# A change to a kernel

A Trainium2 kernel in Tile. Each change is traced through the code before it is run; then its result is given, and at the end why.

## The inputs

From the reference program:

~~~python
D_MODEL = 1024
BATCH = 1
SEQ = 512
DEPTH = 2
CHUNK = 64
MEM_LEN = 256
Q_BLOCK = 128
RMS_EPS = 1e-6
NEG_INF = -1e30
FOX_HEAD_DIM = 64
FOX_HEADS = (D_MODEL // 2) // FOX_HEAD_DIM
DIFF_QK_DIM = 64
DIFF_V_DIM = 2 * DIFF_QK_DIM
DIFF_HEADS = (D_MODEL // 2) // DIFF_V_DIM
ATTN_IN_WIDTH = 3 * FOX_HEADS * FOX_HEAD_DIM + FOX_HEADS + DIFF_HEADS * (4 * DIFF_QK_DIM + DIFF_V_DIM)
MLSTM_HEADS = 4
MLSTM_V_DIM = D_MODEL // MLSTM_HEADS
MLSTM_QK_DIM = MLSTM_V_DIM // 2
MLSTM_CONV = 4
MLSTM_IN_WIDTH = 2 * MLSTM_HEADS * MLSTM_QK_DIM + 2 * MLSTM_HEADS * MLSTM_V_DIM + 2 * MLSTM_HEADS
XATTN_HEADS = 4
XATTN_HEAD_DIM = D_MODEL // XATTN_HEADS
D_FF = 256 * math.ceil(8 * D_MODEL / 3 / 256)
FFN_CONV = 3
N_EVEN = (DEPTH + 1) // 2
N_ODD = DEPTH // 2
kernel_name = "fox_diff_mlstm_convffn_hybrid"
~~~

The reference program's inputs, by name, type and shape:

~~~text
x: float32 [1, 512, 1024]
mem: float32 [1, 256, 1024]
mix_norm: float32 [2, 1024]
xattn_norm: float32 [2, 1024]
mem_norm: float32 [2, 1024]
ffn_norm: float32 [2, 1024]
attn_w_in: float32 [1, 1024, 3080]
attn_fox_bf: float32 [1, 8]
diff_lq1: float32 [1, 64]
diff_lk1: float32 [1, 64]
diff_lq2: float32 [1, 64]
diff_lk2: float32 [1, 64]
diff_subln: float32 [1, 128]
attn_w_out: float32 [1, 1024, 1024]
mlstm_w_in: float32 [1, 1024, 3080]
mlstm_conv_qk: float32 [1, 4, 1024]
mlstm_b_i: float32 [1, 4]
mlstm_b_f: float32 [1, 4]
mlstm_head_norm: float32 [1, 1024]
mlstm_w_out: float32 [1, 1024, 1024]
xattn_wq: float32 [2, 1024, 1024]
xattn_wkv: float32 [2, 1024, 2048]
xattn_wo: float32 [2, 1024, 1024]
ffn_w_up: float32 [2, 1024, 5632]
ffn_conv_w: float32 [2, 3, 5632]
ffn_conv_b: float32 [2, 5632]
ffn_w_down: float32 [2, 2816, 1024]
final_norm: float32 [1024]
~~~

## The kernel

This version passes the check below. Parts that the changes do not touch are left out, as marked.

~~~python
import math
import numpy as np
import concourse.bass as bass
import concourse.tile as tile
from concourse import mybir
from concourse.masks import make_identity
F32 = mybir.dt.float32
F32R = mybir.dt.float32r
I32 = mybir.dt.int32
AF = mybir.ActivationFunctionType
ALU = mybir.AluOpType
AX = mybir.AxisListType
P = 128
SEQ = 512
DM = 1024
KB8 = DM // P
MEM = 256
DFF = 2816
NPAIR = DFF // P
CHUNKS = [(0, 4), (4, 4), (8, 4), (12, 4), (16, 6)]
SEVEN = (4, 5, 6, 7, 8, 9, 10, 11, 12, 13, 14, 15, 17, 18, 19, 20)
# ... lines 22 to 28 stand in the diff
SOFT_PRIO, OGATE_PRIO, V1_PRIO = 5, 18, 31
BIG = 1e30
BANKS = {"s": ("s", 2), "b": ("s", 2), "w": ("w", 2), "t": ("w", 2)}
FOX_Q, FOX_K, FOX_V, FOX_F, DIF_Q, DIF_K, DIF_V = 0, 512, 1024, 1536, 1544, 2056, 2568
VEC = {}
_at = 0
for _name, _n in (
    ("mix", 16), ("xat", 16), ("mem", 16), ("ffn", 16), ("fin", 8),
    ("cw", 2 * 3 * 44), ("cb", 2 * 44), ("mcw", 4 * 8), ("hn", 8), ("sub", 1),
    ("foxb", 1), ("bi", 1), ("bf", 1), ("lam", 256),
):
    VEC[_name] = (_at, _n)
    _at += _n
NVEC = _at
def alternate(ap):
    return ap.rearrange("p (r k) -> p k r", r=2)
def banked(ps):
    return ps.rearrange("p (k r) -> p k r", r=2)
def restored(ps):
    return ps.rearrange("p (k r) -> p r k", r=2)
def folded(ap):
    return ap.rearrange("p (r k) -> p r k", r=2)
class Item:
    def __init__(self, fn, dur, deps, prio, take, free, chain, pre, after, order, load, st):
        self.fn, self.dur, self.deps, self.prio, self.st = fn, dur, list(deps), prio, st
        self.take, self.free, self.chain, self.pre, self.after = take, free, chain, pre, after
        self.order, self.load = [o for o in order if o is not None], load
        self.ready = None
class Plan:
    def __init__(self, prev=None, hold=(), **res):
        self.items = []
        self.t = prev.t if prev else 0.0
        self.eng = dict(prev.eng) if prev else {"A": 0.0, "D": 0.0, "G": 0.0}
        self.res = {k: [0.0] * n for k, n in res.items()}
        self.banks = {b: 0.0 for b in range(4) if b not in hold}
        self.res["acc"] = self.banks.values()
    def add(self, fn, dur=0.0, deps=(), prio=None, take=(), free=(), chain=(), pre=(), after=0.0, order=(), load=(), st=None):
        it = Item(fn, dur, [d for d in deps if d is not None], len(self.items) if prio is None else prio, take, free, chain, pre, after, order, load, st)
        it.n = len(self.items)
        self.items.append(it)
        return it
    def run(self):
        todo = sorted(self.items, key=lambda i: (i.prio, i.n))
        eng, t = self.eng, self.t
        while todo:
            soon, pick = float("inf"), None
            held = set()
            for i in todo:
# ... lines 77 to 79 left out
                if any(len(self.res[r]) < i.take.count(r) for r in i.take):
                    continue
                at = max([i.after] + [d.ready for d in i.deps] + [sorted(self.res[r])[i.take.count(r) - 1] for r in i.take])
# ... lines 83 to 91 left out
            for r in pick.take:
                if r == "acc":
                    b = min(self.banks, key=self.banks.get)
                    del self.banks[b]
                    pick.st.setdefault("banks", []).append(b)
                else:
                    self.res[r].remove(min(self.res[r]))
# ... lines 99 to 113 left out
            for r in pick.free:
                if r == "acc":
                    self.banks[pick.st["banks"].pop(0)] = u
                else:
                    self.res[r].append(u)
# ... lines 119 to 125 left out
        self.take, self.free = take, free
        self.end = None
class Sched:
    def __init__(self, **res):
        self.tasks = []
        self.slots = {r: [0.0] * n for r, n in res.items()}
        self.turn = {r: 0 for r in res}
    def add(self, eng, dur, fn, deps, prio, take=(), free=(), lat=0.25):
        t = Task(eng, dur, fn, deps, prio, take, free, lat)
        t.n = len(self.tasks)
        self.tasks.append(t)
        return t
# ... lines 138 to 142 left out
    def run(self):
# ... lines 144 to 146 left out
        for t in order:
            todo.setdefault(t.eng, []).append(t)
        for t in self.tasks:
            for r, _ in t.take:
                want[r].append(t)
# ... lines 152 to 154 left out
        while any(todo.values()):
# ... lines 156 to 186 left out
            for r, st in t.take:
                want[r].pop(0)
# ... lines 189 to 197 left out
class Builder:
# ... lines 199 to 209 left out
    def til(self, pool, tag, shape=(P, 512), dtype=F32, bufs=None):
        return pool.tile(list(shape), dtype, tag=tag, name=self.nm(tag), bufs=bufs or 2)
# ... lines 212 to 215 left out
        tag, bufs = BANKS[tag]
        return self.til(self.aux, tag, bufs=bufs)
# ... lines 218 to 245 left out
    def p_proj(self, pl, src, xs, evac, chain, deps=(), kdeps=None, edeps=(), prio=None, n=SEQ, nk=KB8, order=None, etake=(), per=2, eorder=(), load=()):
        order = order or list(range(nk))
        st = {}
        last = None
        cuts = list(range(0, nk, per)) + ([nk - 1] if per == 2 and nk > 6 else [])
        for c, e in zip(cuts, cuts[1:] + [nk]):
# ... lines 252 to 260 left out
            d = list(deps) if c == 0 else [last]
# ... lines 262 to 264 left out
            last = pl.add(
                fn, 3 * len(ks) * MM * n / 512, d, prio, take=("acc", "wt") if first else (), free=("wt",) if e == nk else (),
                pre=(("A", 0.12 * nk), ("D", 0.14 * nk)) if first else (), st=st,
            )
        return pl.add(lambda: evac(st["ps"]), 0, [last, *edeps], prio, take=etake, free=("acc",), chain=chain, order=eorder, load=load, st=st)
    def p_proj_tok(self, pl, src, xs, ntok, evac, deps=(), kdeps=None, edeps=(), prio=None, n=512, etake=(), ready=None):
# ... lines 271 to 273 left out
        for k in range(KB8):
# ... lines 275 to 291 left out
            last = pl.add(
                fn, 3 * ntok * MM * n / 512, [*deps, last, *(kdeps or {}).get(k, [])], prio,
                take=(("acc",) * ntok if k == 0 else ()) + (("wt",) if first else ()),
                free=("wt",) if k % per == per - 1 else (), pre=(("A", 0.95), ("D", 1.14)) if first else (), st=st,
            )
        return [
            pl.add(
                lambda t=t: evac(t, st["ps"][t][:, :n]), 0, [last, *edeps], prio, take=etake if t == 0 else (), free=("acc",),
                chain=(("A", 0.1 + 0.4 * n / 512), ("D", 0.07 + 0.6 * n / 512)), st=st,
# ... lines 301 to 303 left out
    def p_norm(self, pl, state, n, done, scale, eps, fin, deps=(), prio=None, after=0.0):
# ... lines 305 to 309 left out
        a = pl.add(one, 0.9 * n / 512, deps, prio, take=("s",), free=("s",), chain=(("D", 0.1), ("G", 1.05)), after=after)
        b = pl.add(lambda: st.update(d=self.diag_cols(st["r"], n)), 0, [a], prio, chain=(("D", 0.2 + 1.2 * n / 512),))
        return pl.add(two, 0.43 * n / 512, [b], prio, take=("s",), free=("s",), chain=(("A", 0.5),))
    def p_row_norm(self, pl, state, scale, eps, to, fin, deps=(), prio=None, fdeps=(), chain=()):
# ... lines 314 to 321 left out
        def spread():
            st["rb"] = self.row_spread(st["d"], to)
        a = pl.add(parts, 0, deps, prio, chain=(("A", 0.52), ("D", 0.6)))
        a = pl.add(sums, 0.43, [a], prio, take=("s",), free=("s",), chain=(("A", 0.5),))
        a = pl.add(turned, 0, [a], prio, chain=(("-", ROW_DMA),))
        a = pl.add(lambda: st.update(d=self.row_root(st["z"])), 0, [a], prio, chain=(("G", 1.05), ("-", ROW_DMA)))
        a = pl.add(spread, 0, [a], prio, chain=(("-", SPREAD_DMA),))
# ... lines 329 to 354 left out
    def x_norm(self, pl, prio=0, after=0.0, deps=()):
        def fin(r, rb):
            self.r, self.rb = r, rb
        return self.p_norm(pl, self.state, SEQ, (self.sp, "rb", 1), 1.0 / DM, EPS, fin, deps, prio, after)
    def rb_to(self):
        return self.sp, "rb", (P, SEQ), F32, 1
    def x_row_norm(self, pl, prio=0, deps=()):
# ... lines 362 to 366 left out
    def p_out(self, pl, src, mixed, kdeps, gain, gi, order, prio, reload=False, order0=None):
        state = {}
        done = []
        for m in range(KB8):
# ... lines 371 to 373 left out
            done.append(
                pl.add(lambda m=m: self.xprep(m, gain, gi, state), 0, [e], prio + m, chain=(("A", 0.52), ("D", 0.66), ("A", 0.52)), order=[order0])
# ... lines 376 to 395 left out
    def diag_cols(self, r, n):
# ... lines 397 to 403 left out
        for part in (rh, rl):
# ... lines 405 to 411 left out
            out.append(dg[:, :nt, :].rearrange("p a b -> p (a b)"))
        return out
    def spread_cols(self, diags, n, pool, tag, bufs=2):
# ... lines 415 to 420 left out
    def first_squares(self, k, st):
# ... lines 422 to 426 left out
        if k in (1, 4):
            st["t"] = self.til(self.mp, "pt", (P, 1536), bufs=3)
# ... lines 429 to 490 left out
    def p_gate(self, pl, weights, w, evac, kdeps=None, edeps=(), prio=0):
# ... lines 492 to 502 left out
        return pl.add(lambda: evac(st["ps"]), 0, [last, *edeps], prio, free=("w",), chain=(("A", 0.5), ("D", 0.6), ("D", 0.6), ("D", 0.4)))
# ... lines 504 to 512 left out
    def log_sigmoid_sum(self, z, h, pool, ta, tb, tc, na=2):
        nc = self.nc
        g = lambda tag: self.til(pool, tag, (P, SEQ), bufs={"num": 4, ta: na}.get(tag, 2))[:h, :]
        e, w, l = g(ta), g(ta), g(tb)
# ... lines 517 to 527 left out
    def spread_row(self, rows, c, tile):
        self.nc.sync.dma_start(tile[:], rows[c : c + 1, :].to_broadcast([P, SEQ]))
    def q_parts(self, ps):
        nc, mp = self.nc, self.mp
        tq = self.til(mp, "tmp")
        nc.vector.scalar_tensor_tensor(out=folded(tq[:]), in0=restored(ps[:]), scalar=-0.125, in1=folded(self.rb[:]), op0=ALU.mult, op1=ALU.mult)
        out = []
        for s in range(2):
            a, b = slice(64 * s, 64 * s + 64), slice(64 - 64 * s, 128 - 64 * s)
            qa = self.til(mp, f"qa{s}", dtype=F32R, bufs=2)
            nc.scalar.copy(qa[a, :], tq[a, :])
            self.sub(qa[b, :], tq[a, :], qa[a, :])
            out.append(qa)
        return out
    def k_parts(self, ps, par):
        nc, mp = self.nc, self.mp
        tk = self.til(mp, "tmp")
        nc.vector.tensor_tensor(out=folded(tk[:]), in0=restored(ps[:]), in1=folded(self.rb[:]), op=ALU.mult)
        out = []
        for s in range(2):
            a, b = slice(64 * s, 64 * s + 64), slice(64 - 64 * s, 128 - 64 * s)
            ka = self.til(mp, f"ka{s}", dtype=F32R, bufs=2)
            kb = self.kbt[s][par]
            nc.scalar.copy(ka[a, :], tk[a, :])
            nc.scalar.copy(ka[b, :], tk[a, :])
            self.sub(kb[a, :], tk[a, :], ka[a, :])
            out.append((ka, kb))
        return out
    def p_qk(self, pl, dq, dk, par, kdeps, edeps, prio):
        st = {}
        q = self.p_proj(
            pl, dq, self.xs, lambda ps: st.update(q=self.q_parts(ps)), (("D", 0.66), ("A", 0.52), ("D", 0.6), ("D", 0.6)), load=(("A", 0.52),),
            kdeps=kdeps, edeps=edeps, prio=prio, etake=("qk",),
        )
        k = self.p_proj(
            pl, dk, self.xs, lambda ps: st.update(k=self.k_parts(ps, par)), (("D", 0.6), ("A", 0.52), ("D", 0.6), ("D", 0.6)), load=(("A", 1.56),),
            kdeps=kdeps, edeps=edeps, prio=prio, eorder=[q],
        )
        return st, [q, k]
    def p_soft(self, pl, st, s, i, bias, deps, prio):
        nc, mp = self.nc, self.mp
        n = P * (i + 1)
        nn = max(n, 256)
        res = {}
        def score():
            qa, (ka, kb) = st["q"][s], st["k"][s]
            ps = self.bank("s")
            b = bias()
# ... lines 576 to 583 stand in the diff
            nc.vector.tensor_tensor_reduce(
                out=to, in0=got, in1=b, scale=1.0, scalar=3.0e38, op0=ALU.add, op1=ALU.min, accum_out=sm[:, 0:1]
            )
        def expo():
            e, sm = res["e"], res["sm"]
            nc.scalar.activation(e[:, :n], e[:, :n], AF.Exp, scale=-1.0, bias=sm[:, 0:1], accum_out=sm[:, 1:2])
            nc.vector.reciprocal(out=sm[:, 2:3], in_=sm[:, 1:2])
        a = pl.add(score, 2 * MM * nn / 512, deps, prio, take=("s", "e"), free=("s",), chain=(("D", 0.07 + 0.54 * n / 512),))
        b = pl.add(expo, 0, [a], prio, chain=(("A", 0.3 + 0.4 * n / 512), ("D", 0.08)))
        return res, a, b
    def p_turn(self, pl, res, i, pt, deps, prio):
        n = (i + 1) / 4
        return pl.add(
            lambda: self.turn(res["e"], i, pt["t"]), 0.43 * n, deps, prio, take=("w",), free=("w", "e"), chain=(("A", 0.1 + 0.4 * n),) if i % 2 else (("D", 0.07 + 0.54 * n),)
# ... lines 598 to 603 stand in the diff
        n = min(i + 1, 3)
        copy = nc.scalar.copy if i % 2 else nc.vector.tensor_copy
        copy(pt[:].rearrange("p (a b) -> p a b", b=512)[:, :n, i * P : (i + 1) * P], ps[:, : n * P].rearrange("p (a b) -> p a b", b=P))
        if i == 3:
            nc.vector.tensor_copy(pt[:, 1024:1152], ps[:, 384:512])
    def weigh(self, v, cols, pt):
        ps = self.bank("w")
        for j in range(4):
            at = 1024 if j == 3 else 640 * j
            self.nc.tensor.matmul(ps[:, j * P : 512], v[j][:, cols], pt[:, at : at + 512 - j * P], start=(j == 0), stop=(j == 3))
        return ps
    def p_values(self, pl, src, edeps, prio, kdeps=None, ready=None):
        out = [None] * 4
        def evac(t, ps):
            out[t] = self.til(self.mp, "v", bufs=8)
            self.nc.scalar.activation(out[t][:], ps, AF.Identity, scale=self.r[:, t : t + 1])
        return out, self.p_proj_tok(pl, src, self.xs, 4, evac, edeps=edeps, prio=prio, kdeps=kdeps, etake=("v",), ready=ready)
    def lam(self):
        nc = self.nc
        a0 = VEC["lam"][0]
        lp = self.til(self.mp, "tmp")[:, :P].rearrange("p (a b) -> p a b", a=2)
        lv = self.vec[:, a0 : a0 + 256].rearrange("p (a b c) -> p a b c", a=2, b=2)
        nc.vector.tensor_tensor(out=lp, in0=lv[:, :, 0, :], in1=lv[:, :, 1, :], op=ALU.mult)
        le = self.til(self.sp, "le", (P, 2), bufs=1)
        nc.vector.tensor_reduce(out=le[:], in_=lp, axis=AX.X, op=ALU.add)
        ly = self.til(self.sp, "ly", (P, 2), bufs=1)
        ln = self.til(self.sp, "ln", (P, 2), bufs=1)
        nc.scalar.activation(ly[:], le[:], AF.Exp)
        nc.scalar.activation(ln[:], ly[:], AF.Ln)
        nc.vector.tensor_tensor(out=ln[:], in0=le[:], in1=ln[:], op=ALU.subtract)
        nc.vector.tensor_scalar(out=ln[:], in0=ln[:], scalar1=1e-4, scalar2=-1e-4, op0=ALU.min, op1=ALU.max)
        nc.vector.scalar_tensor_tensor(out=le[:], in0=ln[:], scalar=1.0, in1=ly[:], op0=ALU.add, op1=ALU.mult)
        self.nlam = self.til(self.sp, "nlam", (P, 1), bufs=1)
        nc.vector.tensor_scalar(out=self.nlam[:], in0=le[:, 1:2], scalar1=le[:, 0:1], scalar2=-0.2, op0=ALU.subtract, op1=ALU.add)
    def mix0(self):
        nc, t, tc = self.nc, self.t, self.tc
        with tc.tile_pool(name="mix0", bufs=1, reuse_waits="tile") as mp:
            self.mp = mp
            self.kbt = [[mp.tile([P, 512], F32R, name=f"kb{s}{i}") for i in range(2)] for s in range(2)]
# ... lines 643 to 659 stand in the diff
            for k in range(KB8):
                nc.sync.dma_start(self.x[k][:], t["x"][k])
                if k < 2:
                    nc.sync.dma_start(vw[0][:, halves[k]], t["dv"][0][:, halves[k]])
                if k == 4:
                    self.load_vec()
            xk, sq, last, vd, sums = {}, {}, None, [], []
            for k in range(KB8):
                def gained(k=k):
                    self.xh[k] = self.til(self.xp, f"xh{k}", dtype=F32R, bufs=1)
                    self.xl[k] = self.til(self.xp, f"xl{k}", dtype=F32R, bufs=1)
                    self.gained(k, self.x[k][:], self.col("mix", k), self.xh[k][:], self.xl[k][:])
                at = X_AT + X_STEP * (k + min(k, 2))
                xk[k] = [pl.add(gained, 0, (), 0, chain=(("A", 0.61), ("D", 0.66)), after=at)]
                c = (("A", 0.52), ("D", 0.6)) if k else (("A", 0.52),)
                last = pl.add(lambda k=k: self.first_squares(k, sq), 0, (), 0, chain=c, after=at, order=[last])
                sums.append(last)
                if k < 2:
                    def part(k=k):
                        self.split(vw[1][:, halves[k]], vw[2][:, halves[k]], vw[0][:, halves[k]])
                    vd.append(pl.add(part, 0, (), 0, chain=(("A", 0.5), ("D", 0.6)), after=at + X_STEP))
            for k in range(2):
                xk[k].append(vd[k])
            last = pl.add(lambda: self.first_sums(sq), 0.86, sums, 0.5, take=("s",))
            def inverse():
                self.r = self.rsqrt(sq["ps"], 4, 1.0 / DM, EPS)
            def diag():
                sq["d"] = self.diag_cols(self.r, SEQ)
            def spread():
                self.rb = self.spread_cols(sq["d"], SEQ, self.sp, "rb", 1)
            norm = pl.add(inverse, 0, [last], 0.5, free=("s",), chain=(("D", 0.1), ("G", 1.05)))
            norm = pl.add(diag, 0, [norm], 0.5, chain=(("D", 1.4),))
            norm = pl.add(spread, 0.43, [norm], 0.5, take=("s",), free=("s",), chain=(("A", 0.5),))
            rows = {}
            def gates(ps):
                z = rows["z"] = self.til(self.memp, "mem", bufs=8)[:8, :]
                self.gate_rows(z, ps, 0, 32, 8, "foxb")
                self.lam()
# ... lines 698 to 709 stand in the diff
                p = 10 + 10 * h
                if h == 0:
                    v, ve = self.p_values(pl, t["dv"], [norm], p - 1, xk, vw[1:])
                st, qk = self.p_qk(pl, t["dq"][h], t["dk"][h], h % 2, xk, [norm], p)
                pt = {}
                got = pl.add(lambda pt=pt: pt.update(t=self.til(mp, "pt", (P, 1536), bufs=3)), 0, qk, p + SOFT_PRIO, take=("pt",))
                ss, ts = [], []
                for i in range(4):
                    n = P * (i + 1)
                    bias = lambda n=n: dmask[:, 512 - n : 512]
                    r1, a1, b1 = self.p_soft(pl, st, 0, i, bias, qk, p + SOFT_PRIO)
                    r2, a2, b2 = self.p_soft(pl, st, 1, i, bias, qk, p + SOFT_PRIO)
                    def both(r1=r1, r2=r2, n=n):
                        e1, s1, e2, s2 = r1["e"], r1["sm"], r2["e"], r2["sm"]
# ... lines 724 to 729 stand in the diff
                pl.add(lambda: None, 0, ss, p + SOFT_PRIO, free=("qk",))
                sq, o = {}, {}
                def weigh(h=h, pt=pt, sq=sq, o=o, v=v):
                    ps = self.weigh(v, slice(h * P, h * P + P), pt["t"])
                    o["o"] = self.til(mp, "ta", bufs=NTA)
                    sq["sq"] = self.til(mp, "tb")
                    nc.scalar.copy(o["o"][:], ps[:])
                    nc.scalar.activation(sq["sq"][:], o["o"][:], AF.Square)
                w = pl.add(weigh, 2.14, ts + ve, p + SOFT_PRIO, take=("w", "ta"), free=("w", "pt"), chain=(("A", 0.5),))
                used.append(w)
                if h == 3:
                    pl.add(lambda: None, 0, used, p + SOFT_PRIO, free=("v",))
                w = pl.add(lambda: None, 0, [w], p + SOFT_PRIO, chain=(("A", 0.52),))
                def scaled(rb, h=h, o=o):
                    q = o["o"]
                    nc.vector.scalar_tensor_tensor(out=q[:], in0=q[:], scalar=sub8, in1=rb[:], op0=ALU.mult, op1=ALU.mult)
                    self.split(mh[4 + h][:], ml[4 + h][:], q[:])
                f = self.p_row_norm(pl, sq, 1.0 / P, EPS, (mp, "hrb", (P, SEQ), F32, 1), scaled, [w], p + SOFT_PRIO, chain=(("D", 0.66),))
                kd[4 + h] = [pl.add(lambda: None, 0, [f], p + SOFT_PRIO, free=("ta",), chain=(("A", 0.52), ("D", 0.6)))]
            for p_ in range(4):
                p = 50 + 10 * p_
                if p_ == 0:
                    v, ve = self.p_values(pl, t["fv"], [norm], p - 1, xk)
                    used = []
                st, qk = self.p_qk(pl, t["fq"][p_], t["fk"][p_], p_ % 2, xk, [norm], p)
                ss = []
                kd[p_] = []
                items = []
                for s in range(2):
                    h = 2 * p_ + s
# ... lines 760 to 768 stand in the diff
                    n = P * (i + 1)
                    for h, s, pt, fb, b, got, ts in items:
                        def bias(i=i, n=n, fb=fb):
                            fm = self.til(mp, "tb")
                            nc.gpsimd.affine_select(
                                out=fm[:, :n], in_=fb["b"][:, :n], pattern=[[-1, n]], compare_op=ALU.is_ge, fill=BIG, base=i * P, channel_multiplier=1
                            )
                            return fm[:, :n]
                        r1, a1, b1 = self.p_soft(pl, st, s, i, bias, qk + [b], p + SOFT_PRIO)
                        def norm1(r1=r1, n=n):
                            e, sm = r1["e"], r1["sm"]
                            nc.vector.tensor_scalar(out=e[:, :n], in0=e[:, :n], scalar1=sm[:, 2:3], scalar2=None, op0=ALU.mult)
# ... lines 781 to 787 stand in the diff
                        at = 1024 if j == 3 else 640 * j
                        for s in range(2):
                            c = p_ * P + 64 * s
                            nc.tensor.matmul(
                                ps[64 * s : 64 * s + 64, j * P : 512], v[j][:, c : c + 64], pts[s]["t"][:, at : at + 512 - j * P],
                                start=(j == 0), stop=(j == 3), tile_position=(0, 64 * s),
                            )
                    if mh[p_] is None:
                        mh[p_], ml[p_] = (self.til(mp, ("ka", "qa")[p_ - 2] + i, dtype=F32R) for i in "01")
                    self.split(mh[p_][:], ml[p_][:], ps[:])
                ts = [d for i in items for d in i[6]]
                kd[p_].append(
                    pl.add(weigh, 2.4, ts + ve, p + SOFT_PRIO, take=("w",), free=("w", "pt", "pt"), chain=(("A", 0.5), ("D", 0.6)))
                )
                used += kd[p_]
                if p_ == 3:
                    pl.add(lambda: None, 0, used, p + SOFT_PRIO, free=("v",))
            self.p_memory(pl, 0, MEM_AT[0], MEM_STEP[0], [g])
            self.p_fill(pl, 0, FILL_AT[0], FILL_PRIO, FILLS)
            self.p_out(pl, t["wo0"], lambda: (mh, ml), kd, "xat", 0, [4, 5, 6, 7, 0, 1, 2, 3], 100, True, self.memnorm)
            pl.run()
            self.plan = pl
    def p_memory(self, pl, layer, at, step, order=()):
        nc, mp = self.nc, self.memp
        state, self.mem = {}, []
        if layer == 0:
            self.memr = self.sp.tile([P, 2], F32, name="memr")
        self.pad(mp, 224)
        raws = {}
        def load(c):
            raws[c] = self.til(self.wp, "raw", (P, 1024), bufs=3)
            nc.sync.dma_start(raws[c][:], self.t["mem"][c])
        last = None
        for c in range(2):
            last = pl.add(lambda c=c: load(c), 0, (), 0, after=at + step * c - 10.0, order=[*order, last])
        done = {}
        for k in range(KB8):
            def prep(k=k):
                both = self.til(mp, "mem", (P, 2, MEM), F32R, bufs=8)
                self.mem.append((both[:, 0, :], both[:, 1, :]))
                hi, lo = self.mem[k]
                raw = raws[k // 4][:, k % 4 * MEM : k % 4 * MEM + MEM]
                if layer == 0:
                    self.squares(k, raw, MEM, state)
                self.gained(k, raw, self.col("mem", layer * 8 + k), hi, lo)
            done[k] = [pl.add(prep, 0, (), 0, after=at + step * (k // 4) + (k % 4) * 0.7, order=[last], chain=(("A", 0.71), ("D", 0.4)), load=(("D", 0.4),) if layer == 0 else ())]
        def fin(r, rb):
            nc.vector.tensor_copy(self.memr[:], r)
# ... lines 836 to 842 left out
        if layer:
            self.memnorm = pl.add(again, 0, done[7], 1, chain=(("-", SPREAD_DMA),))
# ... lines 845 to 848 left out
    def p_fill(self, pl, layer, after, prio, blocks):
        self.fills = []
        for b in range(blocks):
            st = {}
            last = None
            for m in (2 * b, 2 * b + 1):
                for k in range(0, KB8, 4):
# ... lines 856 to 866 left out
                    last = pl.add(
                        fn, 6 * MM, [*(self.memdone[7] if first else ()), last], prio, after=after,
                        take=("wt",) + (("acc",) if m % 2 == 0 else ()) if first else (), free=() if first else ("wt",),
                        pre=(("A", 0.95), ("D", 1.14)) if first else (), st=st,
                    )
            self.fills.append(st)
    def xattn(self, layer):
        nc, t, tc = self.nc, self.t, self.tc
        with tc.tile_pool(name=f"xa{layer}", bufs=1, reuse_waits="tile") as mp:
            self.mp = mp
            pl = Plan(self.plan, [st["banks"][0] for st in self.fills], s=2, w=2, e=4, q=2, pt=2, wt=3)
# ... lines 878 to 887 left out
            for h in range(4):
                p = 10 + 10 * h
                ke = []
                for m in (2 * h, 2 * h + 1):
# ... lines 892 to 895 left out
                    kc = (("D", 0.34), ("A", 0.34), ("D", 0.34))
                    if m < 2 * len(self.fills):
                        st = self.fills[m // 2]
                        ke.append(
# ... lines 900 to 905 left out
                    ke.append(
# ... lines 907 to 912 left out
                for d in range(2):
# ... lines 914 to 918 left out
                    qe.append(
                        self.p_proj(
                            pl, t["xq"][layer, 2 * h + d], self.xs, query, (("D", 0.66), ("A", 0.52), ("D", 0.6)), kdeps=self.xdone, edeps=[norm], prio=p, eorder=list(qe),
# ... lines 922 to 933 left out
                got = pl.add(ptget, 0, qe, p + 5, take=("pt",))
                ss, ts = [], []
                for i in range(4):
                    res = {}
                    sl = slice(i * P, (i + 1) * P)
                    def score(h=h, qs=qs, res=res, sl=sl):
# ... lines 940 to 943 left out
                        e = res["e"] = self.til(mp, "xe", (P, MEM), bufs=4)
                        sm = res["sm"] = self.til(self.sp, "sm", (P, 4), bufs=12)
                        nc.vector.tensor_reduce(out=sm[:, 0:1], in_=sp[:, :MEM], axis=AX.X, op=ALU.max, negate=True)
                        nc.scalar.activation(folded(e[:]), restored(sp[:, :MEM]), AF.Exp, bias=sm[:, 0:1], accum_out=sm[:, 1:2])
                    def scaled(res=res):
                        e, sm = res["e"], res["sm"]
                        nc.vector.reciprocal(out=sm[:, 2:3], in_=sm[:, 1:2])
                        nc.vector.tensor_scalar(out=e[:], in0=e[:], scalar1=sm[:, 2:3], scalar2=None, op0=ALU.mult)
                    def turn(res=res, sl=sl, pts=pts):
                        tp = self.bank("t")
                        for j in range(2):
                            nc.tensor.transpose(tp[:, j * P : (j + 1) * P], res["e"][:, j * P : (j + 1) * P], self.ident[:])
                        self.split(pts["h"][:, :, sl], pts["l"][:, :, sl], tp[:, :MEM].rearrange("p (a b) -> p a b", b=P))
                    a = pl.add(score, 3 * MM, ke + qe, p + 5, take=("s", "e"), free=("s",), chain=(("D", 0.35), ("A", 0.5)))
                    b = pl.add(scaled, 0, [a], p + 5, chain=(("D", 0.35),))
                    ss.append(a)
                    ts.append(pl.add(turn, 0.22, [b, got], p + 5, take=("w",), free=("w", "e"), chain=(("A", 0.3), ("D", 0.35))))
                pl.add(lambda: None, 0, ss, p + 5, free=("q",))
                ws = []
                for d in range(2):
# ... lines 964 to 971 left out
                    ws.append(pl.add(weigh, 6 * MM, ts + ve, p + 5, take=("w",), free=("w",), chain=(("A", 0.5), ("D", 0.6))))
                    kd[2 * h + d] = [ws[-1]]
                pl.add(lambda: None, 0, ws, p + 5, free=("pt",))
# ... lines 975 to 980 left out
    def ffn_steps(self, layer, mp):
        nc, t = self.nc, self.t
        sc = Sched(raw=3, h=3, s2=1, s4=1, a22=1, sa=3, sb=2, ra=2, hs=2, c=1, dr=2, v=1, u2=1, u3=1, act=10, acc=4, s=2, w=2)
        add = sc.add
# ... lines 985 to 992 left out
        def pe(dur, fn, deps, take=(), free=()):
# ... lines 994 to 1033 left out
        def norm():
# ... lines 1035 to 1052 left out
            def spread():
# ... lines 1054 to 1057 left out
            a = add("ACT", 0.6, row, [a], at, (), [("s", st)], ROW_DMA)
            a = add("POOL", 1.05, root, [a], at, (), (), ROW_DMA)
            return add("SP", 0.1, spread, [a], at, (), (), SPREAD_DMA)
# ... lines 1061 to 1066 left out
        def forms(k, at):
# ... lines 1068 to 1083 left out
            formed.append(add("DVE", tt(1024), lambda: self.sub(tl[k][:], st["r"], th[k][:]), [h], at, (), [("sa", st)]))
        def tail(p, st, deps, at):
# ... lines 1086 to 1099 left out
            for j in range(2):
# ... lines 1101 to 1103 left out
                last.append(a)
# ... lines 1105 to 1114 left out
        def rows(st, at):
# ... lines 1116 to 1118 left out
        def plain(p, fill):
            st = {}
            at = clock[0]
            get = rows(st, at + 5.0)
            ready = []
            for j in range(2):
# ... lines 1125 to 1127 left out
                ready.append([add("DVE", 0.6, evac, [last, get, normed], clock[0] + 2.0, (), [("acc", b)])])
                fill()
            tail(p, st, ready, clock[0] + 3.0)
        def seven(p, fill):
# ... lines 1132 to 1143 left out
            def small(s, tag):
                if tag == "s4" and not pads:
                    pads.append(self.pad(mp, 64))
# ... lines 1147 to 1179 left out
            get = rows(st, at + 2.0)
# ... lines 1181 to 1222 left out
            return e
        def fill():
            nonlocal queue
            if queue:
                down(*queue.pop(0))
        normed = norm()
        due = {4 * c + 5 + c // 3: c for c in range(4)}
        for p in range(22):
            if p in due:
                queue += [(due[p], m) for m in range(8)]
            if p == 19:
                queue, late = queue[:-4], queue[-4:]
            (seven if p in SEVEN else plain)(p, fill if p >= 5 else lambda: None)
            if p < 2:
                for k in (2 * p, 2 * p + 1):
                    forms(k, clock[0] + 4.0 * (k % 2))
        queue += late
        while queue:
            fill()
        if layer == 0:
            for m in range(8):
                e = down(4, m, 2)
                a = add("ACT", 1.2, lambda m=m: self.xprep(m, "mix", 1, state), [e], clock[0] + 3.0)
                add("DVE", 1.3, None, [a], clock[0] + 3.0)
        sc.run()
        if layer == 1:
            self.finish(mp, *(list(p) for p in zip(*(acts[p] for p in range(16, 22)))))
            return
        self.state = state
    def mix1(self):
        nc, t, tc = self.nc, self.t, self.tc
        H = 4
        with tc.tile_pool(name="mix1", bufs=1, reuse_waits="tile") as mp:
            self.mp = mp
            pl = Plan(s=2, w=2, at=2, q=2, wt=3)
            norm = self.x_norm(pl, 0, after=5.0)
            gt = {}
            def gates(ps):
                zi = self.til(mp, "cv")[:H, :]
                zf = self.til(mp, "th")[:H, :]
                self.gate_rows(zi, ps, 0, 64, H, "bi")
                self.gate_rows(zf, ps, 32, 96, H, "bf")
                f = self.log_sigmoid_sum(zf, H, mp, "mk", "num", "th")
                nc.vector.tensor_tensor(out=zi, in0=zi, in1=f, op=ALU.subtract)
                mx = self.til(mp, "mk")[:H, :]
                nc.vector.tensor_tensor_scan(out=mx, data0=zi, data1=zi, initial=0.0, op0=ALU.max, op1=ALU.max)
                mt = self.til(mp, "num", bufs=4)[:H, :]
                nc.vector.tensor_tensor(out=mt, in0=f, in1=mx, op=ALU.add)
# ... lines 1271 to 1280 stand in the diff
                    nc.tensor.transpose(ups[:, s * 4 : s * 4 + 4], gt["u"][:, s * P : (s + 1) * P], self.ident[:H, :H])
                gt["c"] = self.til(self.sp, "ucol", (P, 16), bufs=1)
# ... lines 1283 to 1289 stand in the diff
            for nh in range(2):
                def values(tk, ps, nh=nh):
                    v[nh][tk] = self.til(mp, "v", bufs=8)
                    nc.scalar.activation(v[nh][tk][:], ps, AF.Identity, scale=self.r[:, tk : tk + 1])
                ves.append(self.p_proj_tok(pl, t["mv"][nh], self.xs, 4, values, edeps=[norm], prio=2 if nh == 0 else V1_PRIO))
            def conv(ps, blk, scale, tag):
                hs = self.til(mp, "hs", (P, 576), bufs=1)
                nc.gpsimd.memset(hs[:, 0:3], 0.0)
                nc.vector.tensor_tensor(out=folded(hs[:, 3:515]), in0=restored(ps[:]), in1=folded(self.rb[:]), op=ALU.mult)
                c = self.til(mp, "cv")
                w = [self.col("mcw", tap * 8 + blk) for tap in range(4)]
                nc.scalar.activation(c[:], hs[:, 3:515], AF.Identity, scale=w[3])
                for tap in (2, 1, 0):
                    nc.vector.scalar_tensor_tensor(out=c[:], in0=hs[:, tap : tap + 512], scalar=w[tap], in1=c[:], op0=ALU.mult, op1=ALU.add)
                th = self.til(mp, "th")
                nc.scalar.activation(th[:], c[:], AF.Tanh, scale=0.5)
                nc.vector.scalar_tensor_tensor(out=c[:], in0=th[:], scalar=1.0, in1=c[:], op0=ALU.add, op1=ALU.mult)
                out = self.til(mp, tag, bufs=2)
                nc.scalar.activation(out[:], c[:], AF.Copy, scale=scale)
                return out
            mh, ml = [None] * 8, [None] * 8
            kd, turn = {}, []
            cc = (("D", 0.6), ("A", 0.52), ("D", 1.98), ("A", 0.52), ("D", 0.66), ("A", 0.52))
            for h in range(H):
                p = 10 + 10 * h
                st = {"og": {}, "at": {}, "num": {}}
                qe = self.p_proj(
                    pl, t["mqk"][h], self.xs, lambda ps, h=h, st=st: st.update(q=conv(ps, h, 0.5 * 128.0**-0.5, "q")), cc, edeps=[norm], prio=p, etake=("q",)
                )
                ke = self.p_proj(pl, t["mqk"][4 + h], self.xs, lambda ps, h=h, st=st: st.update(k=conv(ps, 4 + h, 0.5, "k")), cc, edeps=[norm], prio=p, eorder=[qe])
                oe = []
                for d in range(2):
                    def gate(ps, d=d, st=st):
                        s_ = st["og"][d] = self.til(mp, "sg", bufs=4)
                        nc.vector.tensor_tensor(out=folded(s_[:]), in0=restored(ps[:]), in1=folded(self.rb[:]), op=ALU.mult)
                        nc.scalar.activation(s_[:], s_[:], AF.Tanh, scale=0.5)
                        nc.vector.tensor_scalar(out=s_[:], in0=s_[:], scalar1=1.0, scalar2=0.5, op0=ALU.add, op1=ALU.mult)
                    oe.append(self.p_proj(pl, t["mog"][2 * h + d], self.xs, gate, (("D", 0.6), ("A", 0.52), ("D", 0.34)), edeps=[norm], prio=p + OGATE_PRIO))
                def most(h=h, st=st):
                    for i, n in enumerate(("mxb", "emt")):
                        st[n] = self.til(mp, n, bufs=2)
                        self.spread_row(gt["d"][i], h, st[n])
                b1 = pl.add(most, 0, [uc, gk, *turn[-1:]], p, chain=(("-", SPREAD_DMA),))
                turn.append(qe)
                got = pl.add(lambda: None, 0, [qe, ke], p + 1, take=("at",))
                ss, xs_ = [], []
                for s in range(4):
                    lo = s * P
# ... lines 1338 to 1351 left out
                    ss.append(a)
                    xs_.append(a)
                pl.add(lambda: None, 0, ss, p + 1, free=("q",))
# ... lines 1355 to 1371 left out
                de = pl.add(dens, 0.86, [se], p + 1, take=("w",), free=("w",), chain=(("A", 0.5),))
                ns = []
                for d in range(2):
# ... lines 1375 to 1387 left out
                    a = pl.add(nums, 2.14, xs_ + ves[h // 2] + [de], p + 1, take=("w",), free=("w",) + (("at",) if d else ()), chain=(("A", 0.5),))
                    ns.append(pl.add(lambda: None, 0, [a], p + 1, chain=(("A", 0.52), ("D", 0.6))))
                def scaled(rb, h=h, st=st):
# ... lines 1391 to 1393 left out
                    for d in range(2):
# ... lines 1395 to 1399 left out
                        elif b == 5:
                            mh[b], ml[b] = (self.til(mp, tag, dtype=F32R) for tag in "qk")
# ... lines 1402 to 1405 left out
                for d in range(2):
                    f = pl.add(lambda: None, 0, [f], p + 3, chain=(("D", 0.6), ("A", 0.52), ("D", 0.6)))
# ... lines 1408 to 1413 left out
    def finish(self, mp, ah, al):
# ... lines 1415 to 1420 left out
        def add(m, ps, c):
            x = self.x[m][:, c]
            nc.vector.tensor_tensor(out=folded(x), in0=restored(ps[:, c]), in1=folded(x), op=ALU.add)
            if m == 0:
                nc.scalar.activation(sq[:, c], x, AF.Square)
            else:
                tmp = self.til(self.sp, "sqt")
                nc.scalar.activation(tmp[:, c], x, AF.Square)
                nc.vector.tensor_tensor(out=sq[:, c], in0=sq[:, c], in1=tmp[:, c], op=ALU.add)
            nc.scalar.activation(x, x, AF.Identity, scale=self.col("fin", m))
# ... lines 1431 to 1436 left out
        def write(ps, t, f, r, vector):
            out = outs.pop(0)
# ... lines 1439 to 1455 left out
        def norm(c):
            r.append(self.rsqrt_cols(sq[:, c], 256, 1.0 / DM, EPS))
# ... lines 1458 to 1500 left out
def layout(i):
# ... lines 1502 to 1527 left out
    rows = lambda v: np.pad(v, (0, P - v.shape[0]))[:, None]
    parts = {
# ... lines 1530 to 1539 left out
        "foxb": rows(i["attn_fox_bf"][0]),
        "bi": rows(i["mlstm_b_i"][0]),
        "bf": rows(i["mlstm_b_f"][0]),
# ... lines 1543 to 1562 left out
~~~

## The check

Each version is built for the chip and then run in the instruction-level simulator with its race detector on. The run must end, and the outputs must be finite and agree with the reference within bounds. A version can fail by a data race, a semaphore race, a deadlock, NaN or inf, wrong values, a read of memory that it has not written, or a refusal by the build. The simulator fills memory that was never written with NaN and refuses most reads of bytes that still belong to an earlier tile. Tile gives a tile its slot at its first write; tiles of one tag take their slots in the order in which the code first writes them, while other ready work may be reordered; a deadlock over slots is found when the kernel is built.

## Change 1, to the kernel above

~~~diff
--- before.py
+++ after.py
@@ -22,7 +22,7 @@
 EPS = 1e-6
 X_AT, X_STEP = 2.6, 0.6
 WARM = 12
-ROW_DMA, SPREAD_DMA = 2.2, 2.8
+ROW_DMA, SPREAD_DMA = 2.5, 3.1
 DECAY_AT = 90.0
 MEM_AT, MEM_STEP = (140.0, 90.0), (24.0, 16.0)
 FILLS, FILL_AT, FILL_PRIO = 2, (210.0, 140.0), 99
@@ -576,8 +576,7 @@
             qs = qa[:, i * P : (i + 1) * P]
             nc.tensor.matmul(banked(ps[:, :nn]), qs, alternate(ka[:, :nn]), start=True, stop=False)
             nc.tensor.matmul(banked(ps[:, :nn]), qs, alternate(kb[:, :nn]), start=False, stop=True)
-            e = res["e"] = self.x[self.turns % 8]
-            self.turns += 1
+            e = res["e"] = self.spare.pop(0)
             got = restored(ps[:, :nn])
             to, got, b = (e[:, :n], got[:, 0, :], b) if n < nn else (folded(e[:, :n]), got, folded(b))
             sm = res["sm"] = self.til(self.sp, "sm", (P, 4), bufs=12)
@@ -598,6 +597,7 @@
         )
     def turn(self, e, i, pt):
         nc = self.nc
+        self.spare.append(e)
         ps = self.bank("t")
         for j in range(i + 1):
             nc.tensor.transpose(ps[:, j * P : (j + 1) * P], e[:, j * P : (j + 1) * P], self.ident[:])
@@ -643,17 +643,17 @@
             for s in range(2):
                 for i in range(2):
                     nc.vector.memset(self.kbt[s][i][64 - 64 * s : 128 - 64 * s, :].bitcast(F32), 0.0)
-            NTA = 3
+            NTA = 2
             sub8 = self.warm[:, 2:3]
             dmask = mp.tile([P, 512], F32, name="dmask")
             nc.vector.memset(dmask[:], 0.0)
             nc.vector.memset(dmask[0:64, 448:512], BIG)
             mh, ml = ([None if k in (2, 3) else mp.tile([P, SEQ], F32R, name=f"{n}{k}") for k in range(8)] for n in ("mh", "ml"))
-            pl = Plan(s=2, w=2, e=8, qk=2, pt=3, ta=NTA, v=2, wt=3)
+            pl = Plan(s=2, w=2, e=8, qk=2, pt=3, ta=NTA, fb=3, v=2, wt=3)
             self.state = {}
-            self.turns = 0
             self.xh, self.xl = [None] * 8, [None] * 8
             self.x = [self.xp.tile([P, SEQ], F32, name=f"x{k}") for k in range(KB8)]
+            self.spare = list(self.x)
             gw = self.gate_weights(t["gate0"], 8, [(0, 0, 40, 8)])
             vw = self.weight_tiles()
             halves = [slice(0, 512), slice(512, 1024)]
@@ -698,12 +698,10 @@
                 nc.vector.tensor_scalar(out=sub8, in0=self.col("sub"), scalar1=0.8, scalar2=None, op0=ALU.mult)
             def decays():
                 rows["f"] = self.log_sigmoid_sum(rows["z"], 8, mp, "ta", "tb", "tmp", NTA)
-            def kept():
                 rows["d"] = self.til(self.dp, "decays", (8, SEQ), bufs=1)
-                nc.sync.dma_start(rows["d"][:], rows["f"])
+                nc.gpsimd.dma_start(rows["d"][:], rows["f"])
             g = self.p_gate(pl, lambda: gw, 40, gates, xk, [norm], 1)
-            g = pl.add(decays, 0, [g], 1, take=("ta", "ta"), free=("ta", "ta"), chain=(("A", 1.0), ("D", 0.6), ("A", 0.5), ("D", 3.4)), after=DECAY_AT)
-            g = pl.add(kept, 0, [g], 1, chain=(("-", ROW_DMA),))
+            g = pl.add(decays, 0, [g], 1, take=("ta", "ta"), free=("ta", "ta"), chain=(("A", 1.0), ("D", 0.6), ("A", 0.5), ("D", 3.4), ("-", ROW_DMA)), after=DECAY_AT)
             kd = {}
             used = []
             for h in range(4):
@@ -724,6 +722,7 @@
                         nc.vector.tensor_tensor(out=s2[:, 3:4], in0=s2[:, 2:3], in1=self.nlam[:], op=ALU.mult)
                         nc.scalar.activation(e2[:, :n], e2[:, :n], AF.Copy, scale=s2[:, 3:4])
                         nc.vector.scalar_tensor_tensor(out=e1[:, :n], in0=e1[:, :n], scalar=s1[:, 2:3], in1=e2[:, :n], op0=ALU.mult, op1=ALU.add)
+                        self.spare.append(e2)
                     c = pl.add(both, 0, [b1, b2], p + SOFT_PRIO, free=("e",), chain=(("D", 0.08), ("A", 0.1 + 0.45 * n / 512), ("D", 0.07 + 0.6 * n / 512)))
                     ss += [a1, a2]
                     ts.append(self.p_turn(pl, r1, i, pt, [c, got], p + SOFT_PRIO))
@@ -760,9 +759,9 @@
                     pt = {}
                     fb = {}
                     def spread(h=h, fb=fb):
-                        fb["b"] = self.til(mp, "ta", bufs=NTA)
+                        fb["b"] = self.til(mp, "fb", bufs=3)
                         self.spread_row(rows["d"], h, fb["b"])
-                    b = pl.add(spread, 0, [g], p, take=("ta",), chain=(("-", SPREAD_DMA),))
+                    b = pl.add(spread, 0, [g], p, take=("fb",), chain=(("-", SPREAD_DMA),))
                     got = pl.add(lambda pt=pt: pt.update(t=self.til(mp, "pt", (P, 1536), bufs=3)), 0, qk, p + SOFT_PRIO, take=("pt",))
                     items.append((h, s, pt, fb, b, got, []))
                 for i in range(4):
@@ -781,7 +780,7 @@
                         c = pl.add(norm1, 0, [b1], p + SOFT_PRIO, chain=(("D", 0.13 + 0.27 * n / 512),))
                         ss.append(a1)
                         ts.append(self.p_turn(pl, r1, i, pt, [c, got], p + SOFT_PRIO))
-                pl.add(lambda: None, 0, ss, p + SOFT_PRIO, free=("qk", "ta", "ta"))
+                pl.add(lambda: None, 0, ss, p + SOFT_PRIO, free=("qk", "fb", "fb"))
                 def weigh(p_=p_, pts=[i[2] for i in items], v=v):
                     ps = self.bank("w")
                     for j in range(4):
@@ -1271,10 +1270,9 @@
                 nc.scalar.activation(mt, mt, AF.Exp, scale=-1.0)
                 gt["rows"] = mx, mt
                 gt["u"] = zi
-            def kept():
                 gt["d"] = [self.til(self.dp, n, (H, SEQ), bufs=1) for n in ("mx", "emt")]
                 for d, v in zip(gt["d"], gt["rows"]):
-                    nc.sync.dma_start(d[:], v)
+                    nc.gpsimd.dma_start(d[:], v)
             def ucols():
                 ups = self.bank("b")
                 for s in range(4):
@@ -1283,7 +1281,7 @@
                 nc.vector.tensor_copy(gt["c"][:], ups[:, :16])
             g = self.p_gate(pl, lambda: self.gate_weights(t["gate1"], 8, [(0, 0, 68, 4), (4, 32, 100, 4)]), 100, gates, edeps=[norm], prio=1)
             g = pl.add(lambda: None, 0, [g], 1, chain=(("A", 1.0), ("D", 5.5), ("A", 0.5)))
-            gk = pl.add(kept, 0, [g], 2, chain=(("-", ROW_DMA),))
+            gk = pl.add(lambda: None, 0, [g], 2, chain=(("-", ROW_DMA),))
             uc = pl.add(ucols, 0.4, [g], 2, take=("s",), free=("s",), chain=(("D", 0.1),))
             v = [[None] * 4, [None] * 4]
             ves = []
~~~

### Trace

**Step 1. Hunks.**
- a: `ROW_DMA`, `SPREAD_DMA` become 2.5, 3.1; plan durations.
- b: `score` takes `e` from `self.spare.pop(0)` instead of `self.x[turns % 8]`.
- c: `turn` appends `e` to `spare`.
- d: `NTA` 3→2; plan resource `fb=3`; `spare = list(self.x)`.
- e: `kept` merged into `decays`; the store of `rows["f"]` to DRAM tile `decays` moves to `gpsimd`.
- f: `both` appends `e2`.
- g: `spread` uses new tag `fb`, bufs 3, taking resource `fb`.
- h: the free list becomes `("qk","fb","fb")`.
- i, j: mix1 `kept` merged into `gates`; stores of `mx`, `emt` on `gpsimd`; `gk` becomes empty.

**Step 2. Can `spare` run empty?** `score` has `take=("s","e")`, with `e=8` and 8 tiles in `spare`. A differential block i takes two; `both` (`free=("e",)`) appends `e2` and `turn` (`free=("w","e")`) appends `e1`. A fox block takes one and `turn` returns one. Each free belongs to an item whose function appends, so list length equals free `e` count at every pick. The pop always finds a tile.

**Step 3. Is a popped tile still live?** `both` appends `e2` after its last read, `scalar_tensor_tensor(... in1=e2[:, :n])`. `turn` appends before its transposes, but no other item runs inside that function, so the next `score` write is traced after the transposes. First trip: x0, x1 popped; `both` returns x1, `turn` returns x0; both go to the tail. Tile orders write after read on these fixed tiles. Earlier readers of `self.x` are `gained` and `first_squares`; every score depends on `qk`, which depends on `xk` and `norm`, so those reads precede. Later, `p_out(..., reload=True)` runs on `kd`, after all turns. The xattn `turn` is a local function and never touches `spare`. Each score writes `e[:, :n]` before `expo` reads it.

**Step 4. Tag `ta` at two slots in `decays`.** `e, w, l = g(ta), g(ta), g(tb)` with `bufs=na=2`: two `ta` tiles, and the item takes `("ta","ta")`, now the whole resource. It can be picked only when no `o["o"]` is held, that is after the `scaled` that reads it has been traced. `weigh` takes `ta` and its chain needs `w`, `s` and tags `tb`, `hrb`; it does not depend on `g`. No plan cycle forms: `decays` holds nothing while waiting, and frees both at once. Two tiles fit two slots, each previous owner having all its readers earlier in trace.

**Step 5. Release of `rows["f"]`.** Its tag is in the omitted lines 517 to 527; the fourth call argument `"tmp"` is the likely one. Its last reader, the store, now follows directly in the same function. Before, other items could allocate between `decays` and `kept`; now none can, so the lifetime shrinks. The reader `spread` depends on `g`, which is now `decays` itself, and `rows["d"]` exists by then. The DRAM tile is (8, 512), written whole; rows h = 0..7 are read.

**Step 6. Legality of the gpsimd stores.** Source SBUF, destination DRAM, both F32 by `til`'s default, 8 or 4 rows of 2 KiB. The Trainium skill, "DMA: Bandwidth & Descriptors", binds only the plain transpose to HWDGE; a plain copy runs from GpSimd. It also warns that a DMA reading what another wrote needs the first's completion semaphore. The store and `spread_row` name the same pool tile, so Tile emits that wait across the two queues. No transpose DMA is added.

**Step 7. Neighbours on the GpSimd queue.** The store waits for the vector chain of `log_sigmoid_sum`. Later Pool work (`row_root`, `affine_select`, the `hs` memset) may queue behind it. Does that chain need later Pool work? Its `ta`, `tb`, `tmp` slots are released by readers traced earlier: a `tb` tile `sq["sq"]` of a head still in flight would imply a held `ta`, which step 4 excludes. The fox `fm` tiles come only after `b`, hence after `g`. No cycle through the queue appears. A VectorE two-port op can delay descriptor writing, which the Trainium skill, "SBUF — State Buffer", describes as a block lasting one instruction.

**Step 8. Tag `fb`.** Three slots, resource 3. p_=0: h0, h1 take slots one and two; h2 takes the third. h3 needs a free, given after `ss` of p_=0, whose scores traced the `affine_select` reads of `fb["b"]`. Then h3, h4 enter; after p_=1 frees, h5, h6; after p_=2, h7. A wrinkle: the free count is anonymous. All spreads depend only on `g`, sorted by `p` then `n`, so they are taken in h order. Could p_=1 finish before p_=0? At that time h3 holds no slot, so its scores cannot run, and p_=1's free cannot come first. Likewise p_=2 needs h5, admitted only after p_=1 frees. Live tiles never exceed three. Resource `qk=2` is taken at q evacuation; a higher p_ could hold it, but projections go in priority order and the `fb` order matches. With `ta` no longer shared, fox spreads cannot starve `weigh` or `decays`.

**Step 9. Space.** `ta` drops one 2 KiB slot; `fb` adds three: net +4 KiB per partition in mix0. Printed mix0 tags: kbt 8, dmask 2, mh/ml 24, pt 18, qa 8, ka 8, v 16, tmp 4, tb 4, ta 4, fb 6, hrb 2 = 104 KiB. Pool xp holds x, xh, xl = 48; `mem` 16, `raw` 12; sum 180 KiB. Split weight tiles and `sp` (rb, sqt) are allocated partly in omitted lines, so the total against the SBUF limit cannot be formed. Signs of tightness exist: x reused as `e`, `mh[2]`, `mh[3]` borrowed from `ka`, `qa`. They also show that mix0 was trimmed with care; an overflow is possible but not shown.

**Step 10. mix1.** `gt["d"]` is now made inside `gates`, after `activation(mt, mt, Exp)`; `mx` and `mt` are written on rows 0..3 before the stores. `most` depends on `gk`, which follows `g`, so `gt["d"]` is set. `mx` is the third `mk` tile with bufs 2; it reuses a slot after `log_sigmoid_sum` reads it, and its release now comes earlier in trace than before.

**Step 11. Durations.** Hunk a shifts pick order and can shift which `acc` bank an item gets. Dependences are explicit and Tile derives waits from the traced order. Tags without a plan resource (`tb`, `hrb`, `sg`, `num`) depend on that order; a shift of 0.3 per DMA could overcommit one, yet no printed line shows it. `both` reads `self.nlam` without a dependence on `g`, but the gate has priority 1 and needs only `xk`, `norm`.

**Step 12. Weighing.** No certain fault was found. The leading possible one is a build refusal for the extra 4 KiB; behind it, a slot deadlock from the shifted order. The riskiest new access is the rewrite of a popped `e`, closed by `self.spare.append(e2)` after the last read and `take=("s", "e")`. The forecast is a pass.

Verdict before the run: it passes the check (chance of passing: 66 in 100).

### Result

The version passed the check. It also gave the right result on a Trainium2 chip.

## Why change 1 passed

A near version produced NaN or inf:

~~~text
NonfiniteError: dt.float32@ta_203_1080_set:[[512, 128], [1, 512]]_acted has 8192 nonfinite elements, 12.5%
~~~

From that version to this one:

~~~diff
--- before.py
+++ after.py
@@ -577,6 +577,5 @@
             nc.tensor.matmul(banked(ps[:, :nn]), qs, alternate(ka[:, :nn]), start=True, stop=False)
             nc.tensor.matmul(banked(ps[:, :nn]), qs, alternate(kb[:, :nn]), start=False, stop=True)
-            e = res["e"] = self.x[self.turns % 8]
-            self.turns += 1
+            e = res["e"] = self.spare.pop(0)
             got = restored(ps[:, :nn])
             to, got, b = (e[:, :n], got[:, 0, :], b) if n < nn else (folded(e[:, :n]), got, folded(b))
@@ -599,4 +598,5 @@
     def turn(self, e, i, pt):
         nc = self.nc
+        self.spare.append(e)
         ps = self.bank("t")
         for j in range(i + 1):
@@ -652,7 +652,7 @@
             pl = Plan(s=2, w=2, e=8, qk=2, pt=3, ta=NTA, fb=3, v=2, wt=3)
             self.state = {}
-            self.turns = 0
             self.xh, self.xl = [None] * 8, [None] * 8
             self.x = [self.xp.tile([P, SEQ], F32, name=f"x{k}") for k in range(KB8)]
+            self.spare = list(self.x)
             gw = self.gate_weights(t["gate0"], 8, [(0, 0, 40, 8)])
             vw = self.weight_tiles()
@@ -723,4 +723,5 @@
                         nc.scalar.activation(e2[:, :n], e2[:, :n], AF.Copy, scale=s2[:, 3:4])
                         nc.vector.scalar_tensor_tensor(out=e1[:, :n], in0=e1[:, :n], scalar=s1[:, 2:3], in1=e2[:, :n], op0=ALU.mult, op1=ALU.add)
+                        self.spare.append(e2)
                     c = pl.add(both, 0, [b1, b2], p + SOFT_PRIO, free=("e",), chain=(("D", 0.08), ("A", 0.1 + 0.45 * n / 512), ("D", 0.07 + 0.6 * n / 512)))
                     ss += [a1, a2]
~~~

The most fragile place is the choice of the softmax buffer `e` among the eight fixed tiles `self.x`. The plan resource `e=8` only counts live buffers. `self.x[self.turns % 8]` assumes they come back in the order taken. They do not: `both` frees `e2` while `e1` stays until `turn`, which also waits on `got` and a `w` bank. A new `score` can then overwrite a tile that still awaits `expo`, `both` or `turn`. Tile orders the accesses as traced, so no race is reported, only bad data.

`self.spare.pop(0)`, with `self.spare.append(e2)` after the last read in `both` and `self.spare.append(e)` in `turn`, ties each tile to its free. This rule comes from the code.

The near version lacks these lines. Its message names a `ta` tile with `_acted`, 8192 of 65536 elements. That fits `nc.scalar.activation(sq["sq"][:], o["o"][:], AF.Square)`, the only printed `nc.scalar.activation` that reads all 128 rows of a `ta` tile; the `ta` tiles of `log_sigmoid_sum` are cut by `[:h, :]` to 8 rows. Likely a clobbered `e`, holding `BIG`-masked scores or exponentiated twice, flowed through `turn` and `weigh` into `o["o"]`. The exact colliding pair is not shown.

The original kernel also used `turns % 8`. Likely only its pick order protected it, under the old `ROW_DMA`, `SPREAD_DMA` and shared `ta`.

The trace in hindsight. Steps 2 and 3 decided it: the list length equals the free `e` count, and each append follows or accompanies the last read. The trace never noticed that the free list repairs a real hazard of `turns % 8` under a new order.

One detail is false: step 5 calls `"tmp"` the fourth call argument. It is the sixth, after `rows["z"]`, `8`, `mp`, `"ta"` and `"tb"`; nothing rests on the count. Step 10's "`mx` is the third `mk` tile" holds by the printed lines, since `e, w` take tag `"mk"` twice.

The pass settles step 9's space doubt (104 and 180 KiB recount) and step 11's slot-deadlock doubt. Steps 3 (`reload`, `norm`), 5 (tag of `rows["f"]`), 7, 9 and 10 rested on left-out lines; step 8's priority order for `qk` was a guess.

To carry over. When a planner counts a resource but the buffer is picked by a rotating index, check that frees happen in take order. If they do not, any change to durations or resources can hand out a live tile, and a free list appended at the last read closes that.
